# Transformer decoder layer: three attention and mixing stages, then an MLP

A Trainium2 kernel in Tile, and a series of changes to it. Each change is traced through the code, then its result is given.

The kernel runs a decoder layer over 512 rows of width 1024, held as four blocks of 128 rows. Weights come in through `load_group`, which splits each part into an F32R high half and its remainder, and `mm3` adds three products of halves into PSUM. Word lists such as `ORDER` and the `x01`, `q0`, `g0` schedules step Python generators, so attention blocks, projections and gates are interleaved in the code. Tiles share slots by tag: `s4`, `w2`, `pt`, `wh`, `wl` in SBUF and `mm`, `ss`, `tt`, `oo` in PSUM. Tile orders the engines by the reads and writes of each tile and hands a slot on when its tile's last reader is done.

## The inputs

The reference program's inputs, by name, type and shape:

~~~text
x: float32 [1, 512, 1024]
positions: int32 [512]
norm_a_g: float32 [1, 1024]
w_in_a: float32 [1, 1024, 4112]
b_forget: float32 [1, 16]
qnorm_a_g: float32 [1, 64]
knorm_a_g: float32 [1, 64]
w_out_a: float32 [1, 1024, 1024]
kv_norm_g: float32 [1024]
w_kv: float32 [1024, 512]
knorm_b_g: float32 [64]
norm_b_g: float32 [1, 1024]
w_in_b: float32 [1, 1024, 2048]
qnorm_b_g: float32 [1, 64]
sinks: float32 [1, 16]
w_out_b: float32 [1, 1024, 1024]
c_2: float32 [1, 1024]
ada_w_2: float32 [1, 1024, 6144]
ada_b_2: float32 [1, 6144]
norm_mix_w_2: float32 [1, 1024]
norm_mlp_w_2: float32 [1, 1024]
w_in_2: float32 [1, 1024, 3624]
hg_lb_logits_2: float32 [1, 512]
hg_onorm_w_2: float32 [1, 512]
cv_w_2: float32 [1, 31, 256]
cv_b_2: float32 [1, 256]
cv_ln_w_2: float32 [1, 256]
cv_ln_b_2: float32 [1, 256]
w_out_2: float32 [1, 1024, 1024]
mlp_w1_2: float32 [1, 1024, 4096]
mlp_w2_2: float32 [1, 4096, 1024]
final_norm_w_2: float32 [1024]
~~~

## The kernel

This version passes the check below. Parts that the changes do not touch are left out, as marked.

~~~python
from contextlib import ExitStack
import numpy as np
import concourse.bass as bass
import concourse.tile as tile
from concourse import mybir
from concourse._compat import with_exitstack
F32 = mybir.dt.float32
F32R = mybir.dt.float32r
BF16 = mybir.dt.bfloat16
U8 = mybir.dt.uint8
I32 = mybir.dt.int32
AF = mybir.ActivationFunctionType
ALU = mybir.AluOpType
AX = mybir.AxisListType
PSUM = bass.MemoryType.PSUM
DRAM = bass.MemoryType.DRAM
EPS = 1e-6
BIG = 1e30
NEG_BIG = -1e30
TINY = 1e-30
MAGIC = 12582912.0
COLS = {}
# ... lines 23 to 27 left out
NCOLS = _n
ROWS = {}
# ... lines 30 to 34 left out
NROWS = _n
CONST = {}
_n = 0
for _name, _w in (("ident", 128), ("causal", 128), ("band", 256), ("lev", 384)):
    CONST[_name] = (_n, _w)
    _n += _w
NCONST = _n
def _two_pi_parts():
    rest, parts = 2 * np.pi, []
    for _ in range(4):
        e = np.floor(np.log2(rest))
        c = np.floor(rest / 2.0 ** (e - 11)) * 2.0 ** (e - 11)
        parts.append(float(c))
        rest -= c
    return parts
@with_exitstack
def decoder_kernel(ctx: ExitStack, tc: tile.TileContext, a: dict, out: bass.AP, upto="all"):
    nc = tc.nc
    te, ve, ac, gp, sy = nc.tensor, nc.vector, nc.scalar, nc.gpsimd, nc.sync
    const = ctx.enter_context(tc.tile_pool(name="const", bufs=1))
    s8 = ctx.enter_context(tc.tile_pool(name="s8", bufs=12))
    wpool = ctx.enter_context(tc.tile_pool(name="wpool", bufs=1))
    work = ctx.enter_context(tc.tile_pool(name="work", bufs=1))
    small = ctx.enter_context(tc.tile_pool(name="small", bufs=1))
    psum = ctx.enter_context(tc.tile_pool(name="psum", bufs=1, space=PSUM))
    dram = ctx.enter_context(tc.tile_pool(name="dram", bufs=1, space=DRAM))
    def S8(shape, dt, name):
        return s8.tile(shape, dt, name=name, tag="s8")
    def W2(name, shape=(128, 512), dt=F32, tag="w2"):
        return work.tile(list(shape), dt, name=name, tag=tag, bufs={"w2": 7, "pt": 3}[tag])
    def S4(shape, name, dt=F32):
        return work.tile(list(shape), dt, name=name, tag="s4", bufs=7)
    def U4(name):
        return S4([128, 1024], name)
    def after(i, dep):
        tc.add_manual_dep(i.ins, dep.ins.name, mybir.DependencyInfo(mybir.DependencyClass.NoSync,
                          mybir.DependencyReason.DATA), reason="not before it is needed")
    def R4(name):
        return work.tile([128, 1024], F32, name=name, tag="r4", bufs=3)
    def SM(w, name):
        return small.tile([128, w], F32, name=name, tag=f"sm{w}", bufs=12 if w <= 8 else {16: 1, 24: 3, 32: 6}[w])
    def PM(name, shape=(128, 512), tag="mm"):
        return psum.tile(list(shape), F32, name=name, tag=tag, bufs={"mm": 3, "ss": 2, "tt": 2, "oo": 1}[tag])
    vlast = [None]
    def note(eng, i):
        if eng is ve:
            vlast[0] = i
        return i
    def ts(eng, o, i, s1, op0, s2=None, op1=None, **kw):
        if op1 is None:
            return note(eng, eng.tensor_scalar(o, i, s1, None, op0=op0, **kw))
        return note(eng, eng.tensor_scalar(o, i, s1, s2, op0=op0, op1=op1, **kw))
    def tt(eng, o, x, y, op):
        return note(eng, eng.tensor_tensor(o, x, y, op=op))
    def stt(o, x, s, y, op0, op1, **kw):
        return note(ve, ve.scalar_tensor_tensor(o, x, s, y, op0=op0, op1=op1, **kw))
    xs = [U4("xx") for _ in range(4)]
    sy.dma_start(xs[0], a["x"][0])
    ident = const.tile([128, 128], F32, name="ident")
    masks = W2("masks")[:, 0:384]
    causb = const.tile([128, 128], BF16, name="causb")
    bandb = const.tile([128, 256], BF16, name="bandb")
    cols = const.tile([128, NCOLS], F32, name="cols")
    sy.dma_start(ident, a["const"][:, 0:128])
    def col(name, j=0, n=1):
        o = COLS[name][0]
        return cols[:, o + j:o + j + n]
    def row_dma(dst, name, j=0, n=None, eng=None):
        o, w = ROWS[name]
        n = w if n is None else n
        src = a["rows"][0:1, o + j:o + j + n]
        return (eng or ac).dma_start(dst, src.to_broadcast([128, n]))
    nag = R4("nag")
    wq0 = [wpool.tile([128, 2, 512], F32, name="raw", tag="raw", bufs=3) for _ in range(3)]
    row_dma(nag, "nag", eng=sy)
    for q in range(3):
        sy.dma_start(wq0[q], a["wa"][0][:, 2 * q:2 * q + 2, :])
        if q > 0:
            sy.dma_start(xs[q], a["x"][q])
    sy.dma_start(xs[3], a["x"][3])
    sy.dma_start(cols, a["cols"])
    sy.dma_start(masks, a["const"][:, 128:512])
    rsm = const.tile([128, 88], F32, name="rsm")
    row_dma(rsm, "sink", 0, 88, eng=sy)
    pos_i = const.tile([128, 4], I32, name="pos_i")
    sy.dma_start(pos_i, a["pos"])
    def late_consts(dep):
        for c in ("qga", "qgb"):
            o = COLS[c][0]
            after(ts(ve, cols[:, o:o + 1], cols[:, o:o + 1], -0.125, ALU.mult), dep)
        after(ve.tensor_copy(identb, ident), dep)
        after(ve.tensor_copy(causb, masks[:, 0:128]), dep)
        after(ve.tensor_copy(bandb, masks[:, 128:384]), dep)
    identb = const.tile([128, 128], BF16, name="identb")
    mhalf = const.tile([128, 16], F32, name="mhalf")
    gp.memset(mhalf, -0.5)
    ones1 = const.tile([128, 1], F32, name="ones1")
    gp.memset(ones1, 1.0)
    warm = const.tile([128, 1], F32, name="warm")
    ac.activation(warm, ones1, AF.Square)
    qsc = const.tile([128, 1], F32, name="qsc")
    gp.memset(qsc, -0.125)
    def low_keys(name):
        t = S8([128, 4, 512], F32R, name)
        gp.memset(t[64:128, 0:4:2].bitcast(F32), 0.0)
        gp.memset(t[0:64, 1:4:2].bitcast(F32), 0.0)
        return t
    def rstd(ss, w, n, name, f=1.0):
        m = SM(w, name + "m")
        ts(ve, m, ss, f / n, ALU.mult, f * EPS, ALU.add)
        r = SM(w, name + "r")
        tt(gp, r, m, mhalf[:, 0:w], ALU.pow)
        return r
    ropes = {}
    def rope_tables():
        pf = SM(4, "pf")
        after(ve.tensor_copy(pf, pos_i), lastn)
        ang = SM(32, "ang")
        tt(ve, ang.rearrange("p (t j) -> p t j", j=8), pf[:, :, None].to_broadcast([128, 4, 8]),
# ... lines 154 to 183 left out
        sn3 = sn.rearrange("p (t j) -> p t j", j=8)
        cs3 = cs.rearrange("p (t j) -> p t j", j=8)
        for w, nm in ((0, "q"), (1, "k")):
            g1 = rsm[:, None, 16 + 32 * w:24 + 32 * w].to_broadcast([128, 4, 8])
            g2 = rsm[:, None, 24 + 32 * w:32 + 32 * w].to_broadcast([128, 4, 8])
            tab = const.tile([128, 4, 2, 2, 8], F32, name="rope" + nm)
            tt(ve, tab[:, :, 0, 0], cs3, g1, ALU.mult)
            tt(ve, tab[:, :, 0, 1], sn3, g1, ALU.mult)
            tt(ve, tab[:, :, 1, 1], cs3, g2, ALU.mult)
            stt(tab[:, :, 1, 0], sn3, -1.0, g2, ALU.mult, ALU.mult)
            ropes[nm] = tab
    gpa = ()
    spare = {"on": False, "n": 0}
    def split_tiles(c):
        spare["n"] += 1
        if spare["on"] and c == 512 and spare["n"] % 5 == 0:
            t = S8([128, 4, 512], F32R, "whl")
            return t[:, 0:2], t[:, 2:4]
        return [wpool.tile([128, 2, c], F32R, name=n, tag=n, bufs=4) for n in ("wh", "wl")]
    def load_group(src, c=512, g=None, gpl=None, pre=(), deps=()):
        res = []
        for half in range(2):
            for q in range(2):
                if len(res) < len(pre):
                    r = pre[len(res)]
                else:
                    r = wpool.tile([128, 2, c], F32, name="raw", tag="raw", bufs=3)
                    sy.dma_start(r, src[:, 4 * half + 2 * q:4 * half + 2 * q + 2, :])
                wh, wl = split_tiles(c)
                if g is None:
                    i = ac.activation(wh, r, AF.Copy), tt(gp if len(res) in (gpa if gpl is None else gpl) else ve, wl, r, wh.bitcast(F32), ALU.subtract)
                    for x, d in zip(i, deps[len(res)] if len(res) < len(deps) else ()):
                        after(x, d)
                else:
                    for k in range(2):
                        kk = 4 * half + 2 * q + k
                        ac.activation(wh[:, k], r[:, k], AF.Identity, scale=g[:, kk:kk + 1])
                        stt(wl[:, k], r[:, k], g[:, kk:kk + 1], wh[:, k].bitcast(F32), ALU.mult, ALU.subtract)
                res.append((wh, wl))
        return res
    def mm3(o, pairs):
        n = len(pairs)
        for i, ((lh, ll), (rh, rl)) in enumerate(pairs):
            te.matmul(o, lh, rh, start=i == 0, stop=False)
            te.matmul(o, lh, rl, start=False, stop=False)
            te.matmul(o, ll, rh, start=False, stop=i == n - 1)
    def gemm_t(xt, w, tb, o, ks=range(8), c0=0):
        xh, xl = xt
        n = o.shape[-1]
        mm3(o, [((xh[k // 4][:, k % 4, tb * 128:tb * 128 + 128], xl[k // 4][:, k % 4, tb * 128:tb * 128 + 128]),
                 (w[k // 2][0][:, k % 2, c0:c0 + n], w[k // 2][1][:, k % 2, c0:c0 + n])) for k in ks])
    def gemm_w(xt, w, c0, m, o, half=None):
        xh, xl = xt
        t = slice(0, 512) if half is None else slice(half * 256, half * 256 + 256)
        mm3(o, [((w[k // 2][0][:, k % 2, c0:c0 + m], w[k // 2][1][:, k % 2, c0:c0 + m]),
                 (xh[k // 4][:, k % 4, t], xl[k // 4][:, k % 4, t])) for k in range(8)])
    def new_xt(name):
        return ([S8([128, 4, 512], F32R, name + f"h{i}") for i in range(2)],
                [S8([128, 4, 512], F32R, name + f"l{i}") for i in range(2)])
    def split_ps(xh, xl, ps):
        return ac.activation(xh, ps, AF.Copy), tt(ve, xl, ps, xh.bitcast(F32), ALU.subtract)
    def to_xt(xt, u, tb, shift=None):
        t = slice(tb * 128, tb * 128 + 128)
        for q in range(2):
            pt = PM("pt", (128, 4, 128), "tt")
            xh, xl = xt[0][q][:, :, t], xt[1][q][:, :, t]
            for k in range(4):
                te.transpose(pt[:, k], u[:, (4 * q + k) * 128:(4 * q + k + 1) * 128], ident)
            if shift is None:
                i = split_ps(xh, xl, pt)
# ... lines 254 to 260 left out
    def norm_r(h, u, name):
        ss = SM(1, name + "s")
        last["sq"] = ac.activation(u, h, AF.Square, accum_out=ss)
        return rstd(ss, 1, 1024, name)
    mod = const.tile([128, 48], F32, name="mod")
    ada = {"j": 0, "c": None}
    ADEP = int("1")
# ... lines 268 to 284 left out
    for nm in ("a", "b", "c"):
        hd[nm] = dram.tile([128, 4, 1024], F32, name="hd" + nm)
    cd = dram.tile([16, 512], F32, name="cd")
# ... lines 288 to 300 left out
    KD = "g"
    def flush(keep=0):
        for g in list(pending):
            if next(g, None) is None:
                pending.remove(g)
        while len(pending) > keep:
            for g in list(pending):
                if next(g, None) is None:
                    pending.remove(g)
# ... lines 310 to 318 left out
        def scaled():
            res = []
            for q in range(nh // 4):
                t = W2("qd", (128, 4, 64))
                tt(ve, t, ps[:, q * 256:q * 256 + 256].rearrange("p (h d) -> p h d", d=64),
                   r[:, 4 * q:4 * q + 4, None].to_broadcast([128, 4, 64]), ALU.mult)
                res.append(t)
            return res
        return scaled
    def rope(q4, tab):
        U = W2("ropeu", (128, 4, 2, 8))
        V = W2("ropev", (128, 4, 2, 8))
        for x0, t, o in ((0, 0, U), (8, 1, V)):
            tt(gp, o, q4[:, :, None, x0:x0 + 8].to_broadcast([128, 4, 2, 8]),
               tab[:, None, t].to_broadcast([128, 4, 2, 8]), ALU.mult)
        tt(gp, q4[:, :, 0:16], U.rearrange("p h a b -> p h (a b)"), V.rearrange("p h a b -> p h (a b)"), ALU.add)
# ... lines 335 to 384 left out
    def pair_t(ts_, parts, tb):
        pt = PM("pt", (128, 4, 128), "tt")
        for q, t in enumerate(ts_):
            for p in range(2):
                te.transpose(pt[:, 2 * q + p], t[:, 2 * p:2 * p + 2].rearrange("p a b -> p (a b)"), ident)
        for q, (g, hi, lo) in enumerate(parts):
            stack(pt[:, 2 * q:2 * q + 2], g, hi, lo, tb)
    def qk_group(xt, w, parts, tab=None, off=None):
        n = 4 * len(parts)
        for tb in range(4):
            ps = PM("psq")
            gemm_t(xt, w, tb, ps)
            flush(2)
            scaled = headnorm(ps[:, :n * 64], n, "hn")
            if off is not None:
                ac.activation(off[:, tb], ps[:, n * 64:], AF.Copy)
            def finish(tb=tb, scaled=scaled):
                qd = scaled()
                for t in qd:
                    if tab is not None:
                        rope(t, tab[:, tb])
                yield 1
                pair_t(qd, parts, tb)
                yield None
            pending.append(finish())
            yield
    def qk_mm(o, q, kh, kl, qs, ks, stop):
        te.matmul(o, q[:, qs], kh[:, ks], start=True, stop=False)
        te.matmul(o, q[:, qs], kl[:, ks], start=False, stop=stop)
    def pair_qk(Q, KH, KL, pl):
        def qk(S, s, i, stop):
            n, h = max(256, 128 * (i + 1)), 2 * pl + s
            qk_mm(S[:, :n], Q[:, h], KH[:, h], KL[:, h], slice(i * 128, i * 128 + 128), slice(0, n), stop)
        return qk
    def run(g):
        for _ in g:
            pass
    def v_group(xt, w, dst, c=512):
        for tb in range(4):
            ps = PM("psv")
            gemm_t(xt, w, tb, ps[:, :c])
            flush(2)
            ac.activation(dst[:, tb], ps[:, :c], AF.Copy)
            yield
    def prob(S, pos_row, n, init, nm, l, name):
        Sp = W2("Sp")
        ve.tensor_tensor_reduce(Sp[:, :n], S, pos_row, 1.0, init, op0=ALU.add, op1=ALU.min, accum_out=nm)
        P = W2("P")
        ac.activation(P[:, :n], Sp[:, :n], AF.Exp, bias=nm, scale=-1.0, accum_out=l)
        return P
    def normalise(P, l):
        rl = SM(1, "rl")
        ve.reciprocal(rl, l)
        gp.tensor_scalar(P, P, rl, 1.0, op0=ALU.mult, op1=ALU.mult)
    cnt = [0, int("5")]
    def evac(o, i):
        cnt[0] += 1
        if cnt[0] % cnt[1]:
            ac.activation(o, i, AF.Copy)
        else:
            ve.tensor_copy(o, i)
    def fox_pair(qk, v, p, pos_of, O):
        for i in range(4):
            n = 128 * (i + 1)
            PT = []
            for s in range(2):
                S = PM("S", tag="ss")
                pos_row, tri = pos_of(s, i)
                qk(S, s, i, not tri)
                if tri:
                    te.matmul(S[:, n - 128:n], identb, causb, start=False, stop=True)
                nm, l = SM(1, "nm"), SM(1, "l")
                P = prob(S[:, :n], pos_row, n, 3e38, nm, l, "fx")
                normalise(P[:, :n], l)
                pt = PM("ptp", (128, 4, 128), "tt")
                for j in range(i + 1):
                    te.transpose(pt[:, j], P[:, j * 128:(j + 1) * 128], ident)
                T = W2("PT", (128, 4, 128), tag="pt")
                evac(T[:, :i + 1], pt[:, :i + 1])
                PT.append(T)
            for j in range(i + 1):
                for s in range(2):
                    te.matmul(O[64 * s:64 * s + 64, i * 128:(i + 1) * 128],
                              v[:, j, (2 * p + s) * 64:(2 * p + s + 1) * 64], PT[s][:, j],
                              start=j == 0, stop=j == i)
            yield
    def gate_unit(xt, w, c0):
        ps = PM("psg")
        gemm_w(xt, w, c0, 128, ps)
        t = W2("tg")
        ac.activation(t, ps, AF.Tanh, scale=0.5)
        y = W2("yg")
        return y, ve.scalar_tensor_tensor(y, t, 1.0, ps, op0=ALU.add, op1=ALU.mult)
    def finish_og(xt, k, o_ap, y):
        og = W2("og")
        stt(og, o_ap, 0.5, y, ALU.mult, ALU.mult)
        xh, xl = xt[0][k // 4][:, k % 4], xt[1][k // 4][:, k % 4]
        gp.tensor_scalar(xh, og, 1.0, 0.0, op0=ALU.mult, op1=ALU.add)
        tt(ve, xl, og, xh.bitcast(F32), ALU.subtract)
    xto = ([None, None], [None, None])
    osb = {}
    def gates(xt, wsrc, half, og, o_of, g=None):
        wg = load_group(wsrc, g=g)
        og[0][half] = S8([128, 4, 512], F32R, "ogh")
        og[1][half] = S8([128, 4, 512], F32R, "ogl")
        for m in range(4):
            y, last = gate_unit(xt, wg, 128 * m)
            finish_og(og, 4 * half + m, o_of(m), y)
        return last
    qkt, vt = {}, {}
    def a_qk(r):
        Q, KH = S8([128, 4, 512], F32R, "Q"), S8([128, 4, 512], F32R, "KH")
        KL = low_keys("KL")
        qkt[r] = Q, KH, KL
        yield from qk_group(xta, wq0 if r == 0 else load_group(a["wa"][r]), ((col("qga"), Q, None), (col("kga"), KH, KL)))
    def a_v(half):
        vt[half] = S8([128, 4, 512], F32, "v")
        yield from v_group(xta, load_group(a["wa"][4 + half]), vt[half])
    def a_fox(p):
        r, pl, half = p // 2, p % 2, p // 4
        Q, KH, KL = qkt[r]
        ck = S4([128, 2, 512], "ck")
        for s in range(2):
            ac.dma_start(ck[:, s], cd[2 * p + s:2 * p + s + 1, :].to_broadcast([128, 512]))
        O = PM("O", tag="oo")
        yield from fox_pair(pair_qk(Q, KH, KL, pl), vt[half], p % 4, lambda s, i: (ck[:, s, :128 * (i + 1)], True), O)
        if pl == 0:
            osb[p // 2] = S4([128, 2, 512], "osb")
        ac.activation(osb[p // 2][:, pl], O, AF.Copy)
        yield
    G = {}
    for w in "q0 q0 q0 q0 v0 v0 R F v0 v0 p0 p0 p0 p0 p0 q1 q1 d2 q1 q1 p1 q2 d2 q2 d2 p1 p1 q2 q2 v1 p1 p2 p2 p2 p2 p3 v1 p3 p3 d2 p1 p3 d2 d2 v1 v1 d2 p4 q3 p2 q3 p3 d2 q3 p4 p4 q3 p4 p5 d2 p5 d2 p5 p5 p4 p6 p6 p6 p6 g0 p6 p7 p7 p7 p7 p5 p7 d2 g1 d2".split():
# ... lines 517 to 525 left out
        elif w[0] == "p":
            if w not in G:
                flush()
                G[w] = a_fox(n)
            next(G[w], None)
        elif w[0] == "g":
            flush()
            lastg = gates(xta, a["wa"][6 + n], n, xto, lambda m, n=n: osb[2 * n + m // 2][:, m % 2])
        else:
            g = G.get(w[:2]) or G.setdefault(w[:2], (a_qk if w[0] == "q" else a_v)(n))
            for _ in range(4 if len(w) == 3 and w[2] == "*" else 1 if len(w) == 2 else int(w[2])):
                next(g, None)
    def residual(xt, wname, src, dst, late, gcast=None, then=None, ks=range(8), gpl=()):
        hs = [S8([128, 2, 1024], F32, "hres") for _ in range(2)]
        for i in range(2):
            for j in range(2):
                after(sy.dma_start(hs[i][:, j], src(2 * i + j)), late)
        for cg in range(2):
            w = load_group(a[wname][cg], gpl=gpl)
            for tb in range(4):
                ps = PM("pso")
                gemm_t(xt, w, tb, ps, ks)
                hv = hs[tb // 2][:, tb % 2, cg * 512:(cg + 1) * 512]
                if gcast is None:
                    tt(ve, hv, ps, hv, ALU.add)
                else:
                    t = W2("gm")
                    tt(ve, t, ps, gcast[:, cg * 512:(cg + 1) * 512], ALU.mult)
                    tt(gp if RPO == 'g' else ve, hv, t, hv, ALU.add)
                if cg == 1:
                    if dst is not None:
                        ac.dma_start(dst[:, tb], hs[tb // 2][:, tb % 2])
                    then(tb, hs[tb // 2][:, tb % 2])
    xtb = new_xt("xb")
    def after_a(tb, h):
        if upto == "A":
            sy.dma_start(out[tb], h)
            return
        u = U4("ub")
        r = norm_r(h, u, "nb")
        ts(ve, u, h, r, ALU.mult)
        to_xt(xtb, u, tb)
    residual(xto, "woa", lambda tb: a["x"][tb], hd["a"], lastg, then=after_a)
    if upto == "A":
        return
    KHb = S8([128, 4, 512], F32R, "KHb")
    KLb = low_keys("KLb")
    spare["on"] = True
    vb = S8([128, 4, 512], F32, "vb")[:, :, 0:256]
    nsink = const.tile([128, 16], F32, name="nsink")
    after(ts(ve, nsink, rsm[:, 0:16], -1.0, ALU.mult), lastg)
    nbg = col("nbg", 0, 8)
    xto = ([None, None], [None, None])
    OT, Qm = {}, {}
    cnt[1] = int("1000")
    def b_kv(_):
        yield from qk_group(xtb, load_group(a["wkv"], g=col("kvg", 0, 8)), ((col("kgb"), KHb, KLb),), ropes["k"], vb)
    def b_q(m):
        Qm[m] = [S8([128, 4, 512], F32R, "Qb") for _ in range(2)]
        yield from qk_group(xtb, load_group(a["wb"][m], g=nbg), tuple((col("qgb"), q, None) for q in Qm[m]),
                            ropes["q"])
    def b_attn(m, n):
        Qs = Qm[m]
        if (m, 0) not in OT:
            for i in range(2):
                OT[m, i] = S4([128, 2, 512], "OT")
        k0, nk = (0, 128) if n == 0 else ((n - 1) * 128, 256)
        nm, l = SM(8, "nm8"), SM(8, "l8")
        Ps = [S4([128, 4, 256], "Pb") for _ in range(2)]
        for s in range(2):
            for i2 in range(2):
                S = PM("S", (128, 2, 256), tag="ss")
                for ii in range(2):
                    i = 2 * i2 + ii
                    qk_mm(S[:, ii], Qs[i // 2][:, 2 * (i % 2) + s], KHb[:, 2 * m + s], KLb[:, 2 * m + s],
                          slice(n * 128, n * 128 + 128), slice(k0, k0 + 256), True)
                for ii in range(2):
                    i = 2 * i2 + ii
                    j = s * 4 + i
                    Sp = W2("Spb")
                    ve.tensor_tensor_reduce(Sp[:, :nk], S[:, ii, :nk], bandb[:, 256 - nk:256], 1.0,
                                            nsink[:, m * 8 + j:m * 8 + j + 1], op0=ALU.add, op1=ALU.min,
                                            accum_out=nm[:, j:j + 1])
                    ac.activation(Ps[s][:, i, :nk], Sp[:, :nk], AF.Exp, bias=nm[:, j:j + 1], scale=-1.0,
                                  accum_out=l[:, j:j + 1])
            yield
        e = SM(8, "e8")
        tt(ve, e, nm, rsm[:, m * 8:m * 8 + 8], ALU.add)
        ac.activation(e, e, AF.Exp)
        rl = SM(8, "rl8")
        tt(ve, rl, l, e, ALU.add)
        ve.reciprocal(rl, rl)
        O = PM("Ob", (128, 4, 128), tag="oo")
        nkb = nk // 128
        PTs = {}
        for s in range(2):
            for i in range(4):
                j = s * 4 + i
                gp.tensor_scalar(Ps[s][:, i, :nk], Ps[s][:, i, :nk], rl[:, j:j + 1], 1.0, op0=ALU.mult, op1=ALU.mult)
            for kb in range(nkb):
                pt = PM("ptp", (128, 4, 128), "tt")
                for i in range(4):
                    te.transpose(pt[:, i], Ps[s][:, i, kb * 128:kb * 128 + 128], ident)
                T = W2("PT", (128, 4, 128), tag="pt")
                evac(T, pt)
                PTs[s, kb] = T
            yield
        for kb in range(nkb):
            for s in range(2):
                g = 2 * m + s
                te.matmul(O[64 * s:64 * s + 64], vb[:, n - nkb + 1 + kb, g * 64:g * 64 + 64],
                          PTs[s, kb], start=kb == 0, stop=kb == nkb - 1)
        for i in range(2):
            evac(OT[m, i][:, :, n * 128:(n + 1) * 128], O[:, 2 * i:2 * i + 2])
        yield
    G = {}
    for w in "k0 k0 k0 k0 q0 q0 q0 x01 x01 x01 q0 q1 d2 x01 x01 x02 x03 x02 x03 x03 x03 x03 x02 x00 q1 d2 x02 x00 d2 q1 d2 x02 d2 q1 x00 x11 x10 x11 d2 x00 x00 g0 x11 x13 x11 x13 x12 x11 x12 d2 x12 x12 x10 x13 x12 d2 x13 x10 x10 x13 x10 g1".split():
# ... lines 643 to 645 left out
        elif w[0] == "x":
            if w not in G:
                flush()
                G[w] = b_attn(n, int(w[2]))
            next(G[w], None)
        elif w[0] == "g":
            flush()
            lastg = gates(xtb, a["wb"][2 + n], n, xto, lambda i, n=n: OT[n, i // 2][:, i % 2], g=nbg)
        else:
            g = G.get(w[:2]) or G.setdefault(w[:2], (b_q if w[0] == "q" else b_kv)(n))
# ... lines 656 to 659 left out
    def mod_col(part):
        c = mod[:, part * 8:part * 8 + 8]
        tt(ve, c, c, col("adab", part * 8, 8), ALU.add)
        return c
# ... lines 664 to 682 left out
    def after_b(tb, h):
        if upto == "B":
            sy.dma_start(out[tb], h)
            return
        u = U4("uc")
        r = norm_r(h, u, "nc")
        stt(u, h, r, A1, ALU.mult, ALU.mult)
        to_xt(xtc, u, tb, sh1)
# ... lines 691 to 695 left out
    idc = const.tile([128, 64], F32, name="idc")
    tt(ve, idc, ident[:, 0:64], ident[:, 64:128], ALU.add)
    levm = const.tile([128, 6, 64], U8, name="levm")
# ... lines 699 to 702 left out
    LAG = "v"
    SELP = "p"
    RPO = "v"
    bigc = const.tile([128, 1], F32, name="bigc")
    gp.memset(bigc, BIG)
    st = {}
    glu_t = {}
    pos_m = {}
    def score(tb):
        n = 128 * (tb + 1)
        sct = work.tile([128, 2, 512], F32, name="sct", tag="r4", bufs=3)
        sc, cur = sct[:, 0], sct[:, 1]
        for h in range(8):
            S = PM("Si", tag="ss")
            te.matmul(S[:, :n], qst[tb][0:96, h], kst[0:96, 0:tb + 1].rearrange("p a b -> p (a b)"),
                      start=True, stop=True)
            rs = W2("rsi")
            ac.activation(rs[:, :n], S[:, :n], AF.Relu, scale=float(32 ** -0.5))
# ... lines 721 to 728 left out
    def select(tb, sct):
        if not pos_m:
            posm = S4([128, 1152], "posm", BF16)
            pos_m.update({1: posm[:, 0:256], 2: posm[:, 256:640], 3: posm[:, 640:1152]})
        n = 128 * (tb + 1)
        sc, cur = sct[:, 0], sct[:, 1]
# ... lines 735 to 743 left out
        cg = SM(1, "cg")
        ve.tensor_scalar(gt[:, :n], sc[:, :n], t, None, op0=ALU.is_gt, op1=ALU.add, accum_out=cg)
        ts(gp if 'e' in SELP else ve, eq[:, :n], sc[:, :n], t, ALU.is_equal)
        ve.tensor_tensor_scan(pre[:, :n], ones1.to_broadcast([128, n]), eq[:, :n], 0.0, op0=ALU.mult, op1=ALU.add)
        need = SM(1, "need")
        ts(ve, need, cg, -1.0, ALU.mult, 128.0, ALU.add)
        stt(eq[:, :n], pre[:, :n], need, eq[:, :n], ALU.is_le, ALU.mult)
        tt(gp if "a" in SELP else ve, gt[:, :n], gt[:, :n], eq[:, :n], ALU.add)
        if "p" in SELP:
            ac.activation(pos_m[tb], gt[:, :n], AF.Identity, scale=-BIG, bias=bigc)
        else:
            ts(ve, pos_m[tb], gt[:, :n], -BIG, ALU.mult, BIG, ALU.add)
    spare["on"] = False
    lbt = SM(4, "lbt")
    lbl = col("lbl", 0, 4)
    after(tt(ve, lbt, lbl, lbl, ALU.subtract), lastg)
    ac.activation(lbt, lbt, AF.Exp)
    lbr = SM(4, "lbr")
    ve.reciprocal(lbr, lbt)
    tt(ve, lbt, lbt, lbr, ALU.mult)
    lb = const.tile([128, 4], F32, name="lb")
    tt(ve, lb, lbt, lbt, ALU.subtract)
    oml = const.tile([128, 4], F32, name="oml")
    ts(ve, oml, lb, -1.0, ALU.mult, 1.0, ALU.add)
    xtm = ([None, None], [None, None])
    def mix_out(q, k, o, f=1.0):
        for part in xtm:
            if part[q] is None:
                part[q] = S8([128, 4, 512], F32R, "xm")
        xh, xl = xtm[0][q][:, k], xtm[1][q][:, k]
        last["m"] = ac.activation(xh, o, AF.Copy, scale=f)
        if f == 1.0:
            tt(ve, xl, o, xh.bitcast(F32), ALU.subtract)
        else:
            stt(xl, o, f, xh.bitcast(F32), ALU.mult, ALU.subtract)
    def hg_gates(hh):
        w = load_group(a["w2"][2 + 2 * hh], gpl=gpc)
        kG = S8([128, 4, 512], F32, "kG")
        qv = S8([128, 4, 512], F32, "qv")
        reset = W2("reset")
        gp.memset(reset, 1.0)
        gp.memset(reset.rearrange("p (c t) -> p c t", t=64)[:, :, 0:1], 0.0)
        for j in range(2):
# ... lines 787 to 789 left out
            E = W2("E")
# ... lines 791 to 803 left out
            ve.tensor_tensor_scan(kG[:, 2 + j], reset, la, 0.0, op0=ALU.mult, op1=ALU.add)
            yield
        for j in range(2):
            ps = PM("pshq")
# ... lines 808 to 831 left out
    def hg_head(h, kG, qv, gv, gg):
# ... lines 833 to 849 left out
        AT = W2("AT", (128, 4, 128), tag="pt")
        gp.memset(AT[64:128, :, 0:64], 0.0)
        D = W2("D", (128, 4, 64))
        OFF = S4([128, 6, 128], "OFF")
        def blocks(x, y):
            ps = PM("psA", (128, 4, 64), "ss")
            for c in range(4):
                for s in range(2):
                    t = slice(c * 128 + s * 64, c * 128 + s * 64 + 64)
                    te.matmul(ps[64 * s:64 * s + 64, c], x[:, t], y[:, t], start=True, stop=True)
            return ps
        tt(ve, D, blocks(k, q), idc[:, None, :].to_broadcast([128, 4, 64]), ALU.mult)
        for lev in range(9):
# ... lines 863 to 867 left out
            X = W2("X")
# ... lines 869 to 907 left out
        O = PM("Oh", (128, 4, 128), tag="oo")
# ... lines 909 to 926 left out
    siw = const.tile([128, 4, 8], F32, name="siw")
    svw = qst = kst = glu = sqk = cv = None
    def u_sv():
        nonlocal svw
        wv = load_group(a["w2v"], 264, gpl=gpc)
        svw = S4([128, 4, 256], "svw")
        for tb in range(4):
            ps = PM("psv2")
            gemm_t(xtc, wv, tb, ps[:, :264])
            ac.activation(svw[:, tb], ps[:, :256], AF.Copy)
            ts(ve, siw[:, tb], ps[:, 256:264], float(8 ** -0.5), ALU.mult)
    def u_iq():
# ... lines 939 to 943 left out
        for tb in range(4):
            ps = PM("psi")
            gemm_t(xtc, wi, tb, ps[:, :288])
            it = S4([128, 9, 3, 32], "it")
            p3 = ps[:, :288].rearrange("p (h d) -> p h d", d=32)
            itr = it.bitcast(F32R)
# ... lines 950 to 953 left out
            ptk = PM("ptk", (128, 4, 128), "tt")
            te.transpose(ptk[0:96, 0], it[:, 8].rearrange("p a b -> p (a b)"), ident)
            ac.activation(kst[0:96, tb], ptk[0:96, 0], AF.Copy)
            if tb > 0:
                qst[tb] = S4([128, 8, 128], "qst", F32R)
                for q in range(2):
                    pt = PM("pti", (128, 4, 128), "tt")
                    for k in range(4):
                        te.transpose(pt[0:96, k], it[:, 4 * q + k].rearrange("p a b -> p (a b)"), ident)
                    evac(qst[tb][0:96, 4 * q:4 * q + 4], pt[0:96])
    def u_cu():
        nonlocal glu
        wc = load_group(a["w2"][1], gpl=gpc)
        glu = S4([128, 2, 512], "glu")
        psa = []
        for m in (2, 3, 0, 1):
            ps = PM("psc")
            gemm_w(xtc, wc, 128 * m, 128, ps)
            if m >= 2:
                t = W2("tc")
                ac.activation(t, ps, AF.Tanh, scale=0.5)
                psa.append(t)
            else:
                stt(glu[:, m], psa[m], 1.0, ps, ALU.add, ALU.mult)
    def u_sqk():
        nonlocal sqk
        wqk = load_group(a["w2"][0], gpl=gpc)
        sqk = S8([128, 4, 512], F32R, "Qs"), S8([128, 4, 512], F32R, "KHs"), low_keys("KLs")
        for tb in range(4):
            ps = PM("psqk")
            gemm_t(xtc, wqk, tb, ps)
            t = W2("qd", (128, 2, 4, 64))
            ac.activation(t, ps.rearrange("p (q h d) -> p q h d", q=2, d=64), AF.Copy)
            pair_t((t[:, 0], t[:, 1]), ((qsc, sqk[0], None), (ones1, sqk[1], sqk[2])), tb)
            if tb % 2:
                yield
    def u_dsa(ps):
        for p in ps:
            O = PM("Od", tag="oo")
            yield from fox_pair(pair_qk(*sqk, p), svw, p, lambda s, i: (causb, False) if i == 0 else (pos_m[i], False), O)
            mix_out(1, p, O)
            yield
    def u_cv(ms=(0, 1)):
        nonlocal cv
        if cv is None:
            cv = S4([128, 2, 512], "cv")
        for m in ms:
            w0 = COLS["cvw"][0] + 31 * m
            ts(ve, cv[:, m], glu[:, m], cols[:, w0 + 30:w0 + 31], ALU.mult)
            for j in range(30):
                d = 30 - j
                stt(cv[:, m, d:512], glu[:, m, 0:512 - d], cols[:, w0 + j:w0 + j + 1], cv[:, m, d:512], ALU.mult, ALU.add)
            ac.activation(cv[:, m], cv[:, m], AF.Identity, bias=col("cvb", m), scale=0.5)
    def u_ln():
        ct = S4([128, 4, 256], "ct")
        for q in range(2):
            pt = PM("ptc", (128, 2, 2, 128), "tt")
            for t2 in range(2):
                for m in range(2):
                    tb = 2 * q + t2
                    te.transpose(pt[:, t2, m], cv[:, m, tb * 128:(tb + 1) * 128], ident)
            for t2 in range(2):
                tb = 2 * q + t2
# ... lines 1017 to 1026 left out
        for m in range(2):
            pt = PM("ptd", (128, 4, 128), "tt")
            for tb in range(4):
                te.transpose(pt[:, tb], ct[:, tb, m * 128:(m + 1) * 128], ident)
            zz = W2("zz")
            ac.activation(zz, pt.rearrange("p a b -> p (a b)"), AF.Identity, bias=col("lnb", m), scale=col("lnw", m))
# ... lines 1033 to 1036 left out
    ORDER = "iq sv s2 s3 f0 f0 f0 s1 v0 v0 t2 f1 f1 f1 cu h1 h1 t3 h0 h1 h0 c1 sqk h1 h0 t1 sqk h0 v1 d1 d1 d1 d1 d1 d0 v1 d0 d0 d0 c0 h2 h2 h2 ln h3 d0 h3 h3 h2 h3".split()
    gens = {}
    def unit(w):
        k, n = w[0], int(w[1]) if w[1].isdigit() else None
        if w == "sqk":
            return u_sqk()
        if k == "f":
            return hg_gates(n)
        if k == "v":
            return hg_values(n, *st["f", n])
        if k == "d":
            return u_dsa((n,))
        return hg_head(n, *st["v", n // 2])
    for w in ORDER:
        k, n = w[0], int(w[1]) if w[1].isdigit() else None
        if w in ("cu", "iq", "sv", "ln"):
            {"cu": u_cu, "iq": u_iq, "sv": u_sv, "ln": u_ln}[w]()
        elif w == "sqk" or k in "fvhd":
            if w not in gens:
                gens[w] = unit(w)
            next(gens[w])
# ... lines 1058 to 1066 left out
    xtf = new_xt("xf")
    def after_c(tb, h):
        if upto == "C":
            sy.dma_start(out[tb], h)
            return
        u = U4("ud")
        r = norm_r(h, u, "nd")
        stt(u, h, r, A2, ALU.mult, ALU.mult)
        to_xt(xtf, u, tb, sh2)
    residual(xtm, "wo2", lambda tb: hd["b"][:, tb], hd["c"], last["m"], gcast=g1, then=after_c, ks=[int(x) for x in "45671023"], gpl=gpo)
    if upto == "C":
        return
    spare["on"] = True
    acc = [S8([128, 2, 1024], F32, "acc") for _ in range(2)]
    ssf = SM(16, "ssf").rearrange("p (t j) -> p t j", j=4)
    gp.memset(ssf, 0.0)
    hs = None
    for g in range(4):
        act = ([None, None], [None, None])
        for q in range(2):
            w = load_group(a["w1"][2 * g + q])
            act[0][q] = S8([128, 4, 512], F32R, "acth")
            act[1][q] = S8([128, 4, 512], F32R, "actl")
            pss = {}
            if (g, q) == (0, 0):
# ... lines 1092 to 1114 left out
        if g == 2:
            hs = [S4([128, 1024], "hfin") for _ in range(4)]
            for i in range(4):
                after(sy.dma_start(hs[i], hd["c"][:, i]), lastm)
        for cg in range(2):
            w = load_group(a["w2m"][2 * g + cg])
# ... lines 1121 to 1157 left out
def _tform(w, c=512):
    w = w.reshape(8, 128, -1, c)
    return w.transpose(2, 1, 0, 3)
def _pc(v):
    return v.reshape(-1, 128).T
def _layout(i):
    f = np.float32
    A = {}
# ... lines 1166 to 1191 left out
    def put(name, v, rows=slice(None)):
        c, n = COLS[name]
        cols[rows, c:c + n] = v
    two = lambda g: np.tile(g.reshape(64), 2)[:, None]
# ... lines 1196 to 1210 left out
    def rput(name, v):
        c, n = ROWS[name]
        rows[0, c:c + n] = v.reshape(-1)
# ... lines 1214 to 1237 left out
def kernel(**inputs):
    import concourse.bacc as bacc
    from concourse.bass_utils import run_bass_kernel_spmd
    arrays = _layout({n: np.asarray(v) for n, v in inputs.items()})
    nc = bacc.Bacc("TRN2", target_bir_lowering=False, num_devices=1)
    aps = {n: nc.dram_tensor(f"in_{n}", v.shape, mybir.dt.from_np(v.dtype), kind="ExternalInput").ap()
           for n, v in arrays.items()}
    out = nc.dram_tensor("out_0", (4, 128, 1024), F32, kind="ExternalOutput").ap()
    with tile.TileContext(nc) as tc:
        decoder_kernel(tc, aps, out)
    r = run_bass_kernel_spmd(nc, [{f"in_{n}": v for n, v in arrays.items()}], core_ids=[0])
    return r.results[0]["out_0"].reshape(1, 512, 1024)
~~~

## The check

Each version is built for the chip and then run in the instruction-level simulator with its race detector on. The run must end, and the outputs must be finite and agree with the reference within bounds. A version can fail by a data race (a PSUM bank conflict among them), a semaphore race, a deadlock, NaN or inf, wrong values, a read of memory that it has not written, or a refusal by the build. The simulator fills memory that was never written with NaN and refuses most reads of bytes that still belong to an earlier tile. Tile gives a tile its slot at its first write; tiles of one tag take their slots in the order in which the code first writes them, while other ready work may be reordered; a deadlock over slots is found when the kernel is built.

## Change 1, to the kernel above

This one passes the check and is taken as given; some later changes start from it.

~~~diff
--- before.py
+++ after.py
@@ -52,7 +52,7 @@
     nc = tc.nc
     te, ve, ac, gp, sy = nc.tensor, nc.vector, nc.scalar, nc.gpsimd, nc.sync
     const = ctx.enter_context(tc.tile_pool(name="const", bufs=1))
-    s8 = ctx.enter_context(tc.tile_pool(name="s8", bufs=12))
+    s8 = ctx.enter_context(tc.tile_pool(name="s8", bufs=10))
     wpool = ctx.enter_context(tc.tile_pool(name="wpool", bufs=1))
     work = ctx.enter_context(tc.tile_pool(name="work", bufs=1))
     small = ctx.enter_context(tc.tile_pool(name="small", bufs=1))
@@ -134,11 +134,10 @@
     ac.activation(warm, ones1, AF.Square)
     qsc = const.tile([128, 1], F32, name="qsc")
     gp.memset(qsc, -0.125)
-    def low_keys(name):
-        t = S8([128, 4, 512], F32R, name)
+    klow = [const.tile([128, 4, 512], F32R, name=f"klow{i}") for i in range(2)]
+    for t in klow:
         gp.memset(t[64:128, 0:4:2].bitcast(F32), 0.0)
         gp.memset(t[0:64, 1:4:2].bitcast(F32), 0.0)
-        return t
     def rstd(ss, w, n, name, f=1.0):
         m = SM(w, name + "m")
         ts(ve, m, ss, f / n, ALU.mult, f * EPS, ALU.add)
@@ -193,11 +192,11 @@
             stt(tab[:, :, 1, 0], sn3, -1.0, g2, ALU.mult, ALU.mult)
             ropes[nm] = tab
     gpa = ()
-    spare = {"on": False, "n": 0}
+    spare = {"set": None, "n": 0}
     def split_tiles(c):
         spare["n"] += 1
-        if spare["on"] and c == 512 and spare["n"] % 5 == 0:
-            t = S8([128, 4, 512], F32R, "whl")
+        if spare["set"] is not None and c == 512 and spare["n"] % 5 == 0:
+            t = klow[spare["set"]]
             return t[:, 0:2], t[:, 2:4]
         return [wpool.tile([128, 2, c], F32R, name=n, tag=n, bufs=4) for n in ("wh", "wl")]
     def load_group(src, c=512, g=None, gpl=None, pre=(), deps=()):
@@ -494,7 +493,7 @@
     qkt, vt = {}, {}
     def a_qk(r):
         Q, KH = S8([128, 4, 512], F32R, "Q"), S8([128, 4, 512], F32R, "KH")
-        KL = low_keys("KL")
+        KL = klow[r % 2]
         qkt[r] = Q, KH, KL
         yield from qk_group(xta, wq0 if r == 0 else load_group(a["wa"][r]), ((col("qga"), Q, None), (col("kga"), KH, KL)))
     def a_v(half):
@@ -569,8 +568,8 @@
     if upto == "A":
         return
     KHb = S8([128, 4, 512], F32R, "KHb")
-    KLb = low_keys("KLb")
-    spare["on"] = True
+    KLb = klow[0]
+    spare["set"] = 1
     vb = S8([128, 4, 512], F32, "vb")[:, :, 0:256]
     nsink = const.tile([128, 16], F32, name="nsink")
     after(ts(ve, nsink, rsm[:, 0:16], -1.0, ALU.mult), lastg)
@@ -753,7 +752,6 @@
             ac.activation(pos_m[tb], gt[:, :n], AF.Identity, scale=-BIG, bias=bigc)
         else:
             ts(ve, pos_m[tb], gt[:, :n], -BIG, ALU.mult, BIG, ALU.add)
-    spare["on"] = False
     lbt = SM(4, "lbt")
     lbl = col("lbl", 0, 4)
     after(tt(ve, lbt, lbl, lbl, ALU.subtract), lastg)
@@ -978,7 +976,7 @@
     def u_sqk():
         nonlocal sqk
         wqk = load_group(a["w2"][0], gpl=gpc)
-        sqk = S8([128, 4, 512], F32R, "Qs"), S8([128, 4, 512], F32R, "KHs"), low_keys("KLs")
+        sqk = S8([128, 4, 512], F32R, "Qs"), S8([128, 4, 512], F32R, "KHs"), klow[0]
         for tb in range(4):
             ps = PM("psqk")
             gemm_t(xtc, wqk, tb, ps)
@@ -1076,7 +1074,6 @@
     residual(xtm, "wo2", lambda tb: hd["b"][:, tb], hd["c"], last["m"], gcast=g1, then=after_c, ks=[int(x) for x in "45671023"], gpl=gpo)
     if upto == "C":
         return
-    spare["on"] = True
     acc = [S8([128, 2, 1024], F32, "acc") for _ in range(2)]
     ssf = SM(16, "ssf").rearrange("p (t j) -> p t j", j=4)
     gp.memset(ssf, 0.0)
~~~

## Change 2, on top of change 1

~~~diff
--- before.py
+++ after.py
@@ -61,9 +61,9 @@
     def S8(shape, dt, name):
         return s8.tile(shape, dt, name=name, tag="s8")
     def W2(name, shape=(128, 512), dt=F32, tag="w2"):
-        return work.tile(list(shape), dt, name=name, tag=tag, bufs={"w2": 7, "pt": 3}[tag])
+        return work.tile(list(shape), dt, name=name, tag=tag, bufs={"w2": 8, "pt": 3}[tag])
     def S4(shape, name, dt=F32):
-        return work.tile(list(shape), dt, name=name, tag="s4", bufs=7)
+        return work.tile(list(shape), dt, name=name, tag="s4", bufs=6)
     def U4(name):
         return S4([128, 1024], name)
     def after(i, dep):
@@ -72,7 +72,7 @@
     def R4(name):
         return work.tile([128, 1024], F32, name=name, tag="r4", bufs=3)
     def SM(w, name):
-        return small.tile([128, w], F32, name=name, tag=f"sm{w}", bufs=12 if w <= 8 else {16: 1, 24: 3, 32: 6}[w])
+        return small.tile([128, w], F32, name=name, tag=f"sm{w}", bufs=12 if w <= 8 else 6)
     def PM(name, shape=(128, 512), tag="mm"):
         return psum.tile(list(shape), F32, name=name, tag=tag, bufs={"mm": 3, "ss": 2, "tt": 2, "oo": 1}[tag])
     vlast = [None]
@@ -90,10 +90,10 @@
         return note(ve, ve.scalar_tensor_tensor(o, x, s, y, op0=op0, op1=op1, **kw))
     xs = [U4("xx") for _ in range(4)]
     sy.dma_start(xs[0], a["x"][0])
-    ident = const.tile([128, 128], F32, name="ident")
-    masks = W2("masks")[:, 0:384]
-    causb = const.tile([128, 128], BF16, name="causb")
-    bandb = const.tile([128, 256], BF16, name="bandb")
+    cst = const.tile([128, 512], F32, name="cst")
+    ident = cst[:, 0:128]
+    causal = cst[:, 128:256]
+    band = cst[:, 256:512]
     cols = const.tile([128, NCOLS], F32, name="cols")
     sy.dma_start(ident, a["const"][:, 0:128])
     def col(name, j=0, n=1):
@@ -113,7 +113,7 @@
             sy.dma_start(xs[q], a["x"][q])
     sy.dma_start(xs[3], a["x"][3])
     sy.dma_start(cols, a["cols"])
-    sy.dma_start(masks, a["const"][:, 128:512])
+    sy.dma_start(cst[:, 128:512], a["const"][:, 128:512])
     rsm = const.tile([128, 88], F32, name="rsm")
     row_dma(rsm, "sink", 0, 88, eng=sy)
     pos_i = const.tile([128, 4], I32, name="pos_i")
@@ -123,9 +123,9 @@
             o = COLS[c][0]
             after(ts(ve, cols[:, o:o + 1], cols[:, o:o + 1], -0.125, ALU.mult), dep)
         after(ve.tensor_copy(identb, ident), dep)
-        after(ve.tensor_copy(causb, masks[:, 0:128]), dep)
-        after(ve.tensor_copy(bandb, masks[:, 128:384]), dep)
+        after(ve.tensor_copy(causb, causal), dep)
     identb = const.tile([128, 128], BF16, name="identb")
+    causb = const.tile([128, 128], BF16, name="causb")
     mhalf = const.tile([128, 16], F32, name="mhalf")
     gp.memset(mhalf, -0.5)
     ones1 = const.tile([128, 1], F32, name="ones1")
@@ -570,7 +570,7 @@
     KHb = S8([128, 4, 512], F32R, "KHb")
     KLb = klow[0]
     spare["set"] = 1
-    vb = S8([128, 4, 512], F32, "vb")[:, :, 0:256]
+    vb = S4([128, 4, 256], "vb")
     nsink = const.tile([128, 16], F32, name="nsink")
     after(ts(ve, nsink, rsm[:, 0:16], -1.0, ALU.mult), lastg)
     nbg = col("nbg", 0, 8)
@@ -602,7 +602,7 @@
                     i = 2 * i2 + ii
                     j = s * 4 + i
                     Sp = W2("Spb")
-                    ve.tensor_tensor_reduce(Sp[:, :nk], S[:, ii, :nk], bandb[:, 256 - nk:256], 1.0,
+                    ve.tensor_tensor_reduce(Sp[:, :nk], S[:, ii, :nk], band[:, 256 - nk:256], 1.0,
                                             nsink[:, m * 8 + j:m * 8 + j + 1], op0=ALU.add, op1=ALU.min,
                                             accum_out=nm[:, j:j + 1])
                     ac.activation(Ps[s][:, i, :nk], Sp[:, :nk], AF.Exp, bias=nm[:, j:j + 1], scale=-1.0,
@@ -988,7 +988,7 @@
     def u_dsa(ps):
         for p in ps:
             O = PM("Od", tag="oo")
-            yield from fox_pair(pair_qk(*sqk, p), svw, p, lambda s, i: (causb, False) if i == 0 else (pos_m[i], False), O)
+            yield from fox_pair(pair_qk(*sqk, p), svw, p, lambda s, i: (causal, False) if i == 0 else (pos_m[i], False), O)
             mix_out(1, p, O)
             yield
     def u_cv(ms=(0, 1)):
~~~

The change keeps the masks as F32 views of a constant `cst`, moves `vb` from `s8` to `s4`, cuts `s4` to six slots and raises `w2` to eight. Two things are to be checked: whether six `s4` slots hold `vb`, `OT` and the `Pb` tiles of interleaved `b_attn` blocks, and whether they hold `qst`, `svw`, `posm`, `glu`, `cv` and `OFF` as `ORDER` interleaves them.

`x01` is the first block to reach its fifth step, where `evac` writes `OT[0, 0]` and `OT[0, 1]`. With `vb`, which every later block still reads, they hold three of the six `s4` slots. The next words are `x02 x03 x02 x03 x03`. A block's first step writes `Ps[0]` and its second writes `Ps[1]`, so `x02`, `x03`, `x02` take slots four, five and six. `Ps[1]` of `x03` is the seventh tile.

No holder can leave. `Ps[0]` of `x03` is last read in the third step, which scales by `rl`; `rl` is made from all eight columns of `l`, and four of those are the `accum_out` of the Exp that writes the missing `Ps[1]`. The tiles of `x02` end in its third and fourth steps, whose `ptp` tiles of tag `tt` are first written after those of `x03`, and those wait for the same `rl`. `vb` is read in the fifth step of `x03`, and `OT` in `g0`. The circle is closed.

The `s4` tiles of `ORDER` are first written later in the same tag, so their count is never reached.

Verdict: it deadlocks.

Result: the version deadlocked.

~~~text
DeadlockException: Deadlock detected!
Tile adaw_4642 (needed by I-4643, InstDMACopy from kernel.py::278) is waiting for a slot of tag 'r4' of pool 'work' (bufs=3); all of that tag's slots are held by adaw_4596, adaw_4599, cact_963.
Tile Pb_4396 (needed by I-4448, InstActivation from kernel.py::608) is waiting for a slot of tag 's4' of pool 'work' (bufs=6); all of that tag's slots are held by OT_4110, OT_4111, Pb_4369, Pb_4370, Pb_4395, vb_3663.
Tile S_4620 (needed by I-4621, InstMatmult from kernel.py::411) is waiting for a slot of tag 'ss' of pool 'psum' (bufs=2); all of that tag's slots are held by S_4541, S_4552.
Tile psg_4960 (needed by I-4961, InstMatmult from kernel.py::226) is waiting for a slot of tag 'mm' of pool 'psum' (bufs=3); all of that tag's slots are held by psq_4563, psq_4648, psq_4713.
[cut]
~~~

## Change 3, on top of change 1

~~~diff
--- before.py
+++ after.py
@@ -61,9 +61,9 @@
     def S8(shape, dt, name):
         return s8.tile(shape, dt, name=name, tag="s8")
     def W2(name, shape=(128, 512), dt=F32, tag="w2"):
-        return work.tile(list(shape), dt, name=name, tag=tag, bufs={"w2": 7, "pt": 3}[tag])
+        return work.tile(list(shape), dt, name=name, tag=tag, bufs={"w2": 8, "pt": 3}[tag])
     def S4(shape, name, dt=F32):
-        return work.tile(list(shape), dt, name=name, tag="s4", bufs=7)
+        return work.tile(list(shape), dt, name=name, tag="s4", bufs=6)
     def U4(name):
         return S4([128, 1024], name)
     def after(i, dep):
@@ -72,7 +72,7 @@
     def R4(name):
         return work.tile([128, 1024], F32, name=name, tag="r4", bufs=3)
     def SM(w, name):
-        return small.tile([128, w], F32, name=name, tag=f"sm{w}", bufs=12 if w <= 8 else {16: 1, 24: 3, 32: 6}[w])
+        return small.tile([128, w], F32, name=name, tag=f"sm{w}", bufs=12 if w <= 8 else 6)
     def PM(name, shape=(128, 512), tag="mm"):
         return psum.tile(list(shape), F32, name=name, tag=tag, bufs={"mm": 3, "ss": 2, "tt": 2, "oo": 1}[tag])
     vlast = [None]
@@ -90,10 +90,10 @@
         return note(ve, ve.scalar_tensor_tensor(o, x, s, y, op0=op0, op1=op1, **kw))
     xs = [U4("xx") for _ in range(4)]
     sy.dma_start(xs[0], a["x"][0])
-    ident = const.tile([128, 128], F32, name="ident")
-    masks = W2("masks")[:, 0:384]
-    causb = const.tile([128, 128], BF16, name="causb")
-    bandb = const.tile([128, 256], BF16, name="bandb")
+    cst = const.tile([128, 512], F32, name="cst")
+    ident = cst[:, 0:128]
+    causal = cst[:, 128:256]
+    band = cst[:, 256:512]
     cols = const.tile([128, NCOLS], F32, name="cols")
     sy.dma_start(ident, a["const"][:, 0:128])
     def col(name, j=0, n=1):
@@ -113,7 +113,7 @@
             sy.dma_start(xs[q], a["x"][q])
     sy.dma_start(xs[3], a["x"][3])
     sy.dma_start(cols, a["cols"])
-    sy.dma_start(masks, a["const"][:, 128:512])
+    sy.dma_start(cst[:, 128:512], a["const"][:, 128:512])
     rsm = const.tile([128, 88], F32, name="rsm")
     row_dma(rsm, "sink", 0, 88, eng=sy)
     pos_i = const.tile([128, 4], I32, name="pos_i")
@@ -123,9 +123,9 @@
             o = COLS[c][0]
             after(ts(ve, cols[:, o:o + 1], cols[:, o:o + 1], -0.125, ALU.mult), dep)
         after(ve.tensor_copy(identb, ident), dep)
-        after(ve.tensor_copy(causb, masks[:, 0:128]), dep)
-        after(ve.tensor_copy(bandb, masks[:, 128:384]), dep)
+        after(ve.tensor_copy(causb, causal), dep)
     identb = const.tile([128, 128], BF16, name="identb")
+    causb = const.tile([128, 128], BF16, name="causb")
     mhalf = const.tile([128, 16], F32, name="mhalf")
     gp.memset(mhalf, -0.5)
     ones1 = const.tile([128, 1], F32, name="ones1")
@@ -569,7 +569,7 @@
         return
     KHb = S8([128, 4, 512], F32R, "KHb")
     KLb = klow[0]
-    spare["set"] = 1
+    pass
     vb = S8([128, 4, 512], F32, "vb")[:, :, 0:256]
     nsink = const.tile([128, 16], F32, name="nsink")
     after(ts(ve, nsink, rsm[:, 0:16], -1.0, ALU.mult), lastg)
@@ -602,7 +602,7 @@
                     i = 2 * i2 + ii
                     j = s * 4 + i
                     Sp = W2("Spb")
-                    ve.tensor_tensor_reduce(Sp[:, :nk], S[:, ii, :nk], bandb[:, 256 - nk:256], 1.0,
+                    ve.tensor_tensor_reduce(Sp[:, :nk], S[:, ii, :nk], band[:, 256 - nk:256], 1.0,
                                             nsink[:, m * 8 + j:m * 8 + j + 1], op0=ALU.add, op1=ALU.min,
                                             accum_out=nm[:, j:j + 1])
                     ac.activation(Ps[s][:, i, :nk], Sp[:, :nk], AF.Exp, bias=nm[:, j:j + 1], scale=-1.0,
@@ -988,7 +988,7 @@
     def u_dsa(ps):
         for p in ps:
             O = PM("Od", tag="oo")
-            yield from fox_pair(pair_qk(*sqk, p), svw, p, lambda s, i: (causb, False) if i == 0 else (pos_m[i], False), O)
+            yield from fox_pair(pair_qk(*sqk, p), svw, p, lambda s, i: (causal, False) if i == 0 else (pos_m[i], False), O)
             mix_out(1, p, O)
             yield
     def u_cv(ms=(0, 1)):
~~~

The change keeps the masks in F32 in `cst`, sets `s4` to six slots and `w2` to eight, and no longer lends `klow[1]` to `split_tiles`. Two things are to be checked: whether six `s4` slots suffice for the tiles live together in the `b_attn` schedule and in `ORDER`, and whether four `wh` and four `wl` slots free in time for every `load_group`.

`vb` stays in `s8`, so at `x02 x03 x02 x03` two `OT` and four `Ps` tiles just fill six `s4` slots. Further on, `x10` has taken its first step and keeps `Ps[0]`. After `g0` come `x11 x13 x11 x13 x12 x11 x12`: `x13` writes two tiles, `x12` one, and the fifth step of `x11` writes `OT[1, 0]` and `OT[1, 1]`. That is 1 + 2 + 1 + 2 = 6. The second `x12` needs a seventh for its `Ps[1]`.

`Ps[0]` of `x12` ends after scaling by `rl`, which needs all of `l`, so also the `accum_out` of the Exp writing `Ps[1]`. The tiles of `x13` end in transposes whose `ptp` tiles follow those of `x12` in tag `tt`. `x10` needs its own `Ps[1]`, first written after this one. `OT` waits for `g1`. The circle is closed, and the `s4` tiles of `ORDER` stand behind it.

A group takes exactly four `wh` and four `wl`. The fourth `q0` precedes `q1`, and the fourth `q1` precedes `g0`, so the weights add no circle.

Verdict: it deadlocks.

Result: the version deadlocked.

~~~text
DeadlockException: Deadlock detected!
Tile A1_5574 (needed by I-5575, InstDMACopy from kernel.py::106) is waiting for a slot of tag 'r4' of pool 'work' (bufs=3); all of that tag's slots are held by adaw_5345, adaw_5348, cact_963.
Tile Pb_5192 (needed by I-5228, InstActivation from kernel.py::608) is waiting for a slot of tag 's4' of pool 'work' (bufs=6); all of that tag's slots are held by OT_4835, OT_4836, Pb_4865, Pb_5125, Pb_5126, Pb_5191.
Tile wh_5602 (needed by I-5604, InstActivation from kernel.py::213) is waiting for a slot of tag 'wh' (without tag= or offset=, a tile's tag is its name) of pool 'wpool' (bufs=4); all of that tag's slots are held by wh_5410, wh_5418, wh_5426, wh_5434.
[cut]
~~~

## Change 4, on top of change 1

~~~diff
--- before.py
+++ after.py
@@ -61,7 +61,7 @@
     def S8(shape, dt, name):
         return s8.tile(shape, dt, name=name, tag="s8")
     def W2(name, shape=(128, 512), dt=F32, tag="w2"):
-        return work.tile(list(shape), dt, name=name, tag=tag, bufs={"w2": 7, "pt": 3}[tag])
+        return work.tile(list(shape), dt, name=name, tag=tag, bufs={"w2": 7, "pt": 2}[tag])
     def S4(shape, name, dt=F32):
         return work.tile(list(shape), dt, name=name, tag="s4", bufs=7)
     def U4(name):
@@ -72,7 +72,7 @@
     def R4(name):
         return work.tile([128, 1024], F32, name=name, tag="r4", bufs=3)
     def SM(w, name):
-        return small.tile([128, w], F32, name=name, tag=f"sm{w}", bufs=12 if w <= 8 else {16: 1, 24: 3, 32: 6}[w])
+        return small.tile([128, w], F32, name=name, tag=f"sm{w}", bufs=12 if w <= 8 else 6)
     def PM(name, shape=(128, 512), tag="mm"):
         return psum.tile(list(shape), F32, name=name, tag=tag, bufs={"mm": 3, "ss": 2, "tt": 2, "oo": 1}[tag])
     vlast = [None]
@@ -90,10 +90,10 @@
         return note(ve, ve.scalar_tensor_tensor(o, x, s, y, op0=op0, op1=op1, **kw))
     xs = [U4("xx") for _ in range(4)]
     sy.dma_start(xs[0], a["x"][0])
-    ident = const.tile([128, 128], F32, name="ident")
-    masks = W2("masks")[:, 0:384]
-    causb = const.tile([128, 128], BF16, name="causb")
-    bandb = const.tile([128, 256], BF16, name="bandb")
+    cst = const.tile([128, 512], F32, name="cst")
+    ident = cst[:, 0:128]
+    causal = cst[:, 128:256]
+    band = cst[:, 256:512]
     cols = const.tile([128, NCOLS], F32, name="cols")
     sy.dma_start(ident, a["const"][:, 0:128])
     def col(name, j=0, n=1):
@@ -113,7 +113,7 @@
             sy.dma_start(xs[q], a["x"][q])
     sy.dma_start(xs[3], a["x"][3])
     sy.dma_start(cols, a["cols"])
-    sy.dma_start(masks, a["const"][:, 128:512])
+    sy.dma_start(cst[:, 128:512], a["const"][:, 128:512])
     rsm = const.tile([128, 88], F32, name="rsm")
     row_dma(rsm, "sink", 0, 88, eng=sy)
     pos_i = const.tile([128, 4], I32, name="pos_i")
@@ -123,9 +123,9 @@
             o = COLS[c][0]
             after(ts(ve, cols[:, o:o + 1], cols[:, o:o + 1], -0.125, ALU.mult), dep)
         after(ve.tensor_copy(identb, ident), dep)
-        after(ve.tensor_copy(causb, masks[:, 0:128]), dep)
-        after(ve.tensor_copy(bandb, masks[:, 128:384]), dep)
+        after(ve.tensor_copy(causb, causal), dep)
     identb = const.tile([128, 128], BF16, name="identb")
+    causb = const.tile([128, 128], BF16, name="causb")
     mhalf = const.tile([128, 16], F32, name="mhalf")
     gp.memset(mhalf, -0.5)
     ones1 = const.tile([128, 1], F32, name="ones1")
@@ -602,7 +602,7 @@
                     i = 2 * i2 + ii
                     j = s * 4 + i
                     Sp = W2("Spb")
-                    ve.tensor_tensor_reduce(Sp[:, :nk], S[:, ii, :nk], bandb[:, 256 - nk:256], 1.0,
+                    ve.tensor_tensor_reduce(Sp[:, :nk], S[:, ii, :nk], band[:, 256 - nk:256], 1.0,
                                             nsink[:, m * 8 + j:m * 8 + j + 1], op0=ALU.add, op1=ALU.min,
                                             accum_out=nm[:, j:j + 1])
                     ac.activation(Ps[s][:, i, :nk], Sp[:, :nk], AF.Exp, bias=nm[:, j:j + 1], scale=-1.0,
@@ -988,7 +988,7 @@
     def u_dsa(ps):
         for p in ps:
             O = PM("Od", tag="oo")
-            yield from fox_pair(pair_qk(*sqk, p), svw, p, lambda s, i: (causb, False) if i == 0 else (pos_m[i], False), O)
+            yield from fox_pair(pair_qk(*sqk, p), svw, p, lambda s, i: (causal, False) if i == 0 else (pos_m[i], False), O)
             mix_out(1, p, O)
             yield
     def u_cv(ms=(0, 1)):
~~~

The change keeps the masks as F32 views of a constant `cst`, cuts the `pt` tag from three slots to two and gives the wider `SM` tags six each. Two things are to be checked: whether the four `PTs` of a `b_attn` block can pass through two `pt` slots, and whether `AT` in `hg_head` and `PT` in `fox_pair` can share those slots as `ORDER` interleaves them.

A block with `nkb` equal to 2 writes `PTs[0, 0]`, `PTs[0, 1]`, `PTs[1, 0]`, `PTs[1, 1]`; its matmuls read (0, 0), (1, 0), (0, 1), (1, 1). The first two tiles fill both slots. The first matmul needs only `PTs[0, 0]`, `vb` and `O`, so it is ready and may run ahead. It frees a slot for `PTs[1, 0]`, whose matmul frees that slot for `PTs[1, 1]`. Third, fourth and fifth steps keep one block order, `x01 x03 x02 x00 x11 x12 x13 x10`, so the single `oo` bank follows the same order as `pt`.

`fox_pair` writes two `T` tiles per `i` and reads both before its `yield`. `AT` is a local of `hg_head`; `h1` overlaps `h0`, and `h2` overlaps `h3`, making two. `d1` starts after the last `h0`, and four `d0` words precede `h2`; the fifth only runs `mix_out`.

Per partition, `pt` gives back 2048 bytes and `bandb` 512; `cst` adds 1536 and `SM` at most 5·64 + 3·96 = 608, so the pools shrink. `causal` and `band` view the columns that `masks` held.

Verdict: it passes the check.

Result: the version passed the check.

## Change 5, on top of change 4

~~~diff
--- before.py
+++ after.py
@@ -569,7 +569,7 @@
         return
     KHb = S8([128, 4, 512], F32R, "KHb")
     KLb = klow[0]
-    spare["set"] = 1
+    pass
     vb = S8([128, 4, 512], F32, "vb")[:, :, 0:256]
     nsink = const.tile([128, 16], F32, name="nsink")
     after(ts(ve, nsink, rsm[:, 0:16], -1.0, ALU.mult), lastg)
~~~

The change removes the assignment `spare["set"] = 1`, so `split_tiles` always takes its pair from the `wh` and `wl` tags and never from `klow[1]`. Two things are to be checked: whether four `wh` and four `wl` slots free for each `load_group` without waiting on work behind it, and whether generators holding weights across a `yield` can still finish their `gemm_t` reads.

`load_group` makes four pairs, so one group fills the four `wh` and four `wl` slots, and its readers are the `gemm_t` or `gemm_w` calls given that group. In the second schedule four `k0` words precede `q0`, the fourth `q0` precedes the first `q1`, and the fourth `q1` precedes `g0`; `gates` reads its group within one word. `residual`, `u_sv` and `u_cu` read each group in the pass that loads it, and each pass of the MLP loops over `w1` and `w2m` rebinds `w` to its own group. A new group therefore waits for matmuls earlier in the code, and none of those needs a pair from a later group.

`qk_group` yields after each `tb` with its weights held. The `x` words in between run `b_attn`, which takes `s4`, `w2`, `pt` and PSUM slots. The three `f0` words are adjacent, as are the three `f1`. Between the two `v1` words stand `d1` and `d0`, which run `fox_pair` on tiles already made. `hg_head`, between the two `sqk` words, is handed `kG, qv, gv, gg`.

A held pair keeps its slot until its last read, so the resumed `gemm_t` finds the same weights and asks only for an `mm` bank.

Verdict: it passes the check.

Result: the version passed the check.
